# A change to a kernel

A Trainium2 kernel in Tile for eight cores. Each change is traced through the code before it is run; then its result is given, and at the end why.

## The inputs

From the reference program:

~~~python
D_MODEL = 1024
BATCH = 1
SEQ = 512
DEPTH = 2
N_BRANCH = 4
HEAD_DIM = 64
BRANCH_WIDTH = D_MODEL // N_BRANCH
N_HEADS = BRANCH_WIDTH // HEAD_DIM
NORM_EPS = 1e-6
RW_DECAY_LORA = 64
RW_AAA_LORA = 64
RW_GATE_LORA = 128
RW_DECAY_SCALE = 0.606531
RW_LN_EPS = 64e-5
SB_BLOCK = 128
RET_CHUNK = 128
RET_GN_EPS = 1e-5
ROPE_BASE = 10000.0
CONV_WIDTH = 31
CONV_LN_EPS = 1e-5
D_FF = 2816
N_EXPERTS = 8
TOP_K = 2
D_FF_EXPERT = 1408
MOE_BLOCK = 256
RW_IN = 3 * BRANCH_WIDTH + RW_DECAY_LORA + RW_AAA_LORA + RW_GATE_LORA
SB_IN = 3 * BRANCH_WIDTH
RET_IN = 4 * BRANCH_WIDTH
CONV_IN = 2 * BRANCH_WIDTH
N_IN = RW_IN + SB_IN + RET_IN + CONV_IN
MIX_SPLITS = [RW_IN, RW_IN + SB_IN, RW_IN + SB_IN + RET_IN]
RW_SPLITS = [BRANCH_WIDTH, 2 * BRANCH_WIDTH, 3 * BRANCH_WIDTH,
             3 * BRANCH_WIDTH + RW_DECAY_LORA, 3 * BRANCH_WIDTH + RW_DECAY_LORA + RW_AAA_LORA]
kernel_name = "hybrid_rwkv7_stickbreak_retnet_conformer_moe"
~~~

The reference program's inputs, by name, type and shape, before any split over the cores:

~~~text
x: bfloat16 [1, 512, 1024]
norm_mix: bfloat16 [2, 1024]
w_in: bfloat16 [2, 1024, 3328]
rw_mu: bfloat16 [2, 1024]
rw_w0: bfloat16 [2, 256]
rw_w2: bfloat16 [2, 64, 256]
rw_a0: bfloat16 [2, 256]
rw_a2: bfloat16 [2, 64, 256]
rw_g2: bfloat16 [2, 128, 256]
rw_k_k: bfloat16 [2, 256]
rw_k_a: bfloat16 [2, 256]
rw_r_k: bfloat16 [2, 4, 64]
rw_ln_w: bfloat16 [2, 256]
rw_ln_b: bfloat16 [2, 256]
sb_q_norm: bfloat16 [2, 64]
sb_k_norm: bfloat16 [2, 64]
ret_gn: bfloat16 [2, 256]
conv_dw: bfloat16 [2, 31, 256]
conv_b: bfloat16 [2, 256]
conv_ln_w: bfloat16 [2, 256]
conv_ln_b: bfloat16 [2, 256]
w_gate: bfloat16 [2, 4, 1024, 1024]
w_branch: bfloat16 [2, 4, 256, 1024]
w_out: bfloat16 [2, 1024, 1024]
norm_ffn: bfloat16 [2, 1024]
ffn_w1: bfloat16 [1, 1024, 2816]
ffn_w3: bfloat16 [1, 1024, 2816]
ffn_w2: bfloat16 [1, 2816, 1024]
router: bfloat16 [1, 1024, 8]
moe_w1: bfloat16 [1, 8, 1024, 1408]
moe_w3: bfloat16 [1, 8, 1024, 1408]
moe_w2: bfloat16 [1, 8, 1408, 1024]
~~~

## The kernel

This version passes the check below. Parts that the changes do not touch are left out, as marked.

~~~python
import numpy as np
import ml_dtypes
from concourse import mybir
import concourse.bass as bass
BF = mybir.dt.bfloat16
F32 = mybir.dt.float32
AF = mybir.ActivationFunctionType
OP = mybir.AluOpType
ALL = ("core_a", "core_b", "hbm")
GROUPS = [list(range(8))]
S = 512
D = 1024
# ... lines 13 to 24 left out
def _consts():
# ... lines 26 to 53 left out
    for r in range(8):
# ... lines 55 to 61 left out
        kk = np.arange(S)
# ... lines 63 to 74 left out
    ol = np.zeros((8, 128, 8), np.float32)
    for r in range(8):
        ol[r, :, :r] = 1
    c["onel"] = ol
# ... lines 79 to 94 stand in the diff
        def ps(shape=(128, 512), dt=F32, tag="po"):
            return PS.tile(list(shape), dt, name="bank_" + tag, tag=tag)
        def pr(shape=(128, 512), dt=F32):
            return ps(shape, dt, "pr")
        loads = {}
        def load(pool, name, shape, dt, src, eng=None, tag=None):
            t_ = pool.tile(list(shape), dt, name=name, tag=tag or name, bufs=2 if tag == "wi" else 1)
            loads[name] = (eng or nc.sync).dma_start(out=t_[:], in_=src)
            return t_
        def cload(name, dt, per_core=False):
            src = cd[name]
# ... lines 106 to 114 left out
        identb = cload("ident", BF)
        pcol = {}
        for nm in ("norm_mix", "norm_ffn"):
            t_ = CP.tile([128, 2, 8], BF, name="pb_" + nm)
            for l in range(2):
                (nc.sync if nm == "norm_mix" and l == 0 else nc.gpsimd).dma_start(
                    out=t_[:, l], in_=ins[nm][l].rearrange("(j p) -> p j", p=128))
            f_ = CP.tile([128, 2, 8], F32, name="pf_" + nm)
# ... lines 123 to 139 stand in the diff
            wi = WP.tile([128, 8, 1152], BF, name="wi", tag="wi", bufs=2)
            cols = [(0, 0, 64), (64, 256, 64), (128, 512, 64), (192, 1280, 64), (576, 2048, 64), (704, 1792, 64),
                    (832, 1024, 64), (896, 2560, 64), (960, 1536, 64), (1024, 2304, 64)]
            for dst, so, n in cols[:3]:
                nc.sync.dma_start(out=wi[:, :, dst:dst + n], in_=src[:, :, bass.ds(h64 + so, n)])
            nc.sync.dma_start(out=wi[:, :, 256:512], in_=src[:, :, 768:1024])
# ... lines 146 to 152 left out
            wc = WP.tile([128, 8, 2, 4, 32], BF, name="wc")
# ... lines 154 to 156 left out
        def load_params():
            def col(name, src, n, L=2, off=0, dyn=None, dst=None):
                t_ = CP.tile([128, L], BF, name="pb_" + name)
                a = src if dyn is None else src[:, bass.ds(dyn + off, n)]
                nc.gpsimd.dma_start(out=t_[0:n, :], in_=a.rearrange("l c -> c l"))
                f_ = CP.tile([128, L], F32, name="pf_" + name)
                V.tensor_copy(f_[0:n, :], t_[0:n, :])
                pcol[name] = f_
            mu = ins["rw_mu"]
            t_ = CP.tile([128, 4, 2], BF, name="pb_mu")
# ... lines 167 to 173 left out
            V.tensor_copy(muf[:], t_[:])
            omu = CP.tile([128, 4, 2], F32, name="omu")
            V.tensor_scalar(omu[:], muf[:], -1.0, 1.0, op0=OP.mult, op1=OP.add)
            pcol["mu"], pcol["omu"] = muf, omu
            for nm in ("rw_w0", "rw_a0", "rw_k_k", "rw_k_a", "rw_ln_w", "rw_ln_b", "ret_gn"):
                col(nm, ins[nm], 64, dyn=h64g)
# ... lines 180 to 186 stand in the diff
            V.tensor_scalar(ka[:], pcol["rw_k_a"][0:64], -0.5, 1.0, op0=OP.mult, op1=OP.add)
# ... lines 188 to 198 stand in the diff
            for l in range(2):
                for s in range(4):
                    st = (30 - s) % 4
                    n = 8 if s < 3 else 7
                    src = ins["conv_dw"][l][st:31:4, bass.ds(pidg * 32, 32)]
                    nc.gpsimd.dma_start(out=dwb[32 * s:32 * s + 32, l, 8 - n:8], in_=src.rearrange("m c -> c m"))
# ... lines 205 to 207 left out
        wi, wc = load_win(0)
# ... lines 209 to 212 left out
            g2 = WP.tile([128, 64], BF, name="rg2")
# ... lines 214 to 228 left out
        sel4 = CP.tile([128, 32], F32, name="sel4")
        V.tensor_copy(sel4[:], identb[:, 0:32])
        for s in range(1, 4):
            V.tensor_tensor(sel4[:], sel4[:], identb[:, 32 * s:32 * s + 32], op=OP.add)
        def load_merge(l):
            wg = WP.tile([128, 4, 8, 128], BF, name="wg")
# ... lines 235 to 245 stand in the diff
        mergew = load_merge(0)
        oneh = cload("oneh", F32, True)
        onel = cload("onel", F32, True)
# ... lines 249 to 258 left out
        def allgather(dst, src):
            with tc.collective(replica_groups=GROUPS, shared_outs=[dst[:]], sems=1) as cc:
                (rv,) = cc.sems
                inc = cc.remote_dma_broadcast_einops(dst[:], src[:], remote_sem=rv, repeat="R p f -> S p R f")
                cc.wait_inc(rv, inc, acquire=[dst[:]])
        def alltoall(dst, src):
            with tc.collective(replica_groups=GROUPS, shared_outs=[dst[:]], sems=1) as cc:
# ... lines 266 to 274 stand in the diff
        hT = hTp[:, :, 2:S + 2]
        zero1 = CP.tile([128, 1], F32, name="zero1")
        V.memset(zero1[:], 0.0)
        def first_norm():
            ss = P.tile([128, 4], F32, name="ss0")
            rs = P.tile([128, 4], F32, name="rs0")
# ... lines 281 to 288 stand in the diff
            for j in range(8):
                p_ = ps((128, 512), BF)
                for b in range(4):
                    T.transpose(p_[:, 128 * b:128 * b + 128], xs[:, b, 128 * j:128 * j + 128], identb[:])
                if j % 2:
                    A.activation(hT[:, j], p_[:], AF.Copy, scale=pcol["norm_mix"][:, 0, j:j + 1])
                else:
                    V.tensor_scalar(hT[:, j], p_[:], pcol["norm_mix"][:, 0, j:j + 1], None, op0=OP.mult)
            p_ = ps((128, 512), BF)
            xo = P.tile([128, 4, 128], BF, name="xo", tag="send")
            V.tensor_copy(xo[:], xt[:, :, bass.ds(pidv * 128, 128)])
# ... lines 300 to 330 stand in the diff
            pc = lambda n, p=64: pcol[n][0:p, l:l + 1]
            f4 = lambda a: a.rearrange("p c t -> p (c t)")
# ... lines 333 to 351 stand in the diff
                for j in range(8):
                    T.matmul(p_[0:m], lhsT=wi[:, j, c0:c0 + m], rhs=hT[:, j], start=(j == 0), stop=(j == 7))
                return p_
# ... lines 355 to 361 stand in the diff
                A.activation(e[0:n], p_[0:n, 2:258], AF.Copy, scale=pcol["omu"][0:n, idx, l:l + 1])
                V.scalar_tensor_tensor(o[0:n], p_[0:n, 1:257], pcol["mu"][0:n, idx, l:l + 1], e[0:n], op0=OP.mult, op1=OP.add)
                return o
            rk = shifted(projh(0), 128, 0, t256("rk", p=128))
            wa = shifted(projh(256), 128, 2, t256("wa", p=128))
            pqg = projq(832)
            psk = proj(192, 64)
            gg = shifted(projh(384), 128, 3, t256("gg", p=128))
            vv = shifted(projh(128, 64), 64, 1, P.tile([64, 256], BF, name="vv"))
            r_ = rk[0:64]
            k_ = t256("k_")
# ... lines 373 to 397 stand in the diff
                V.tensor_copy(tw2[:], wa[64:128])
                pz = pr()
                T.matmul(pz[0:64, 0:256], lhsT=w2t[0:64], rhs=tw[0:64], start=True, stop=True)
                T.matmul(pz[0:64, 256:512], lhsT=a2t[0:64], rhs=tw2[:], start=True, stop=True)
                lw = t256("lw")
                A.activation(lw[:], pz[0:64, 0:256], AF.Tanh, scale=0.5, bias=pc("rw_w0"))
                ta = t256("ta")
                A.activation(ta[:], pz[0:64, 256:512], AF.Tanh, scale=0.5, bias=pc("rw_a0"))
# ... lines 406 to 413 stand in the diff
                A.activation(Pi[:], L_[:], AF.Exp, scale=-1.0)
                Pp = t256("Pp")
                V.tensor_tensor(Pp[:], L_[:], lw[:], op=OP.subtract)
                A.activation(Pp[:], Pp[:], AF.Exp)
                km = t256("km")
                V.tensor_scalar(km[:], ta[:], pc("rw_k_a"), pc("omka"), op0=OP.mult, op1=OP.add)
# ... lines 420 to 434 left out
                mtx = P.tile([128, 4096], BF, name="mtx", tag="big2")
                MT = mtx[:, 0:1024].rearrange("p (c q t) -> p c q t", c=2, q=4)
                xm = mtx[:, 1024:2048].rearrange("p (q c t) -> p q c t", q=4, c=2)
                tok = mtx[:, 2048:2560].rearrange("p (c q t) -> p c q t", c=2, q=4)
# ... lines 439 to 442 left out
                for q in range(1):
                    V.tensor_tensor(xm[:, q], pX[:], invm[:, q].unsqueeze(1).to_broadcast([128, 2, 128]), op=OP.mult)
                for c in range(2):
                    cs = slice(128 * c, 128 * c + 128)
                    p_ = pr()
                    arc = ar[:, c].rearrange("p a t -> p (a t)")
# ... lines 449 to 454 stand in the diff
                X, Xt = xm[:, 0], xt16
                Ti, Tti = b2("Ti0"), b2("Tti0")
                V.tensor_tensor(f4(Ti[:]), f4(X), id4[:], op=OP.add)
                V.tensor_tensor(f4(Tti[:]), f4(Xt[:]), id4[:], op=OP.add)
                ptA = pr((128, 2, 4, 64), BF)
# ... lines 460 to 468 left out
                for q in range(3):
# ... lines 470 to 475 left out
                    if q < 2:
                        A.activation(Xn[:], pn[:], AF.Copy)
                        A.activation(Xtn[:], pnt[:], AF.Copy)
                        X, Xt = Xn, Xtn
# ... lines 480 to 510 left out
                gh = b2("gh")
# ... lines 512 to 531 left out
                allgather(sg, se)
                pe = pr((128, 2, 128))
                for c in range(2):
# ... lines 535 to 547 stand in the diff
                gate = t256("gate", BF)
                A.activation(gate[:], pbg[0:64, 256:512], AF.Copy)
                s0 = P.tile([64, 64], BF, name="s0")
                V.tensor_scalar(s0[:], sg[:, bass.ds((pidv // 2) * 2, 1), :].rearrange("p o k -> p (o k)"), flag[:], None, op0=OP.mult)
                psC = pr((128, 64))
# ... lines 553 to 569 stand in the diff
                om = mix[:, 0:1536].bitcast(F32)
                at = mix[:, 1536:2304]
                for q, (o, n, co) in enumerate(((0, 256, 0), (256, 512, 257))):
                    p_ = ps()
                    T.matmul(p_[:, 0:n], lhsT=qs[:, 128 * q:128 * q + 128], rhs=ks[:, 0:n], start=True, stop=False)
                    T.matmul(p_[:, 0:n], lhsT=identb[:], rhs=sbneg[:, o:o + n], start=False, stop=True)
# ... lines 576 to 580 left out
                rq2 = t256("rq2", p=128)
                V.tensor_tensor(rq2[:], prq[:, 0:256], rotq[:], op=OP.mult)
                rq = t256("rq", BF)
                V.tensor_tensor(rq[:], rq2[0:64], rq2[64:128], op=OP.add)
                prk = proj(576)
                rk2 = ring("sf", "rk2", [128, S])
# ... lines 587 to 614 stand in the diff
                        T.matmul(pvt[:, b], lhsT=hT[:, j, 128 * b:128 * b + 128], rhs=wi[:, j, 960:1088], start=(j == 0), stop=(j == 7))
                vt = mix[:, 3072:3584].rearrange("p (b c) -> p b c", b=4)
                A.activation(vt, pvt[:], AF.Copy)
                ptt = ps((128, 6, 128), BF)
                for j in range(6):
                    T.transpose(ptt[:, j], at[:, 128 * j:128 * j + 128], identb[:])
# ... lines 621 to 627 left out
                qoff = [0, 0, 128, 128]
                coff = [0, 256, 512, 640]
                qn = [256, 256, 128, 128]
                rs_ = mix[:, 2304:3072]
                for js, o, n in (((0, 1), 0, 512), ((2, 3), 512, 256)):
                    p_ = ps()
# ... lines 634 to 702 stand in the diff
            for i in range(4):
                p_ = ps()
                pv_ = p_[:].rearrange("p (k b i) -> p b k i", k=4, b=2)
                for h in range(4):
                    if i == 0:
                        T.matmul(p_[:].rearrange("p (b t) -> p b t", b=2), lhsT=wb[0:64, 0, h],
                                 rhs=rb[0:64, 2 * h:2 * h + 2, 0:256], start=(h == 0), stop=(h == 3))
                    elif i < 3:
                        base, c0 = ((64, 0), (0, 256))[i - 1]
# ... lines 712 to 722 left out
            G.tensor_tensor(mg[2][:], mg[2][:], mg[3][:], op=OP.add)
            mb = ring("b1", "mb", [128, S], BF)
            V.tensor_tensor(mb[:], mg[0][:], mg[2][:], op=OP.add)
            rm = P.tile([128, 8, S], BF, name="rm", tag="big0")
            allgather(rm, mb)
            p_ = ps()
# ... lines 729 to 739 stand in the diff
            hid = P.tile([128, nt, S], BF, name="hid", tag="hid")
            for f in range(nt):
                m = min(128, nf - 128 * f)
                p1, p3 = ps(), ps()
                for j in range(8):
                    T.matmul(p1[0:m], lhsT=w1[:, j, 128 * f:128 * f + m], rhs=hT[:, j], start=(j == 0), stop=(j == 7))
                for j in range(8):
                    T.matmul(p3[0:m], lhsT=w3[:, j, 128 * f:128 * f + m], rhs=hT[:, j], start=(j == 0), stop=(j == 7))
                th = ring("sf", "fth", [128, S])
# ... lines 749 to 761 left out
            rx = P.tile([128, 8, S], BF, name="rx", tag="big2")
            alltoall(rx, sx)
            p_ = ps()
            for r in range(8):
                T.matmul(p_[:], lhsT=identb[:], rhs=rx[:, r], start=(r == 0), stop=(r == 7))
            V.scalar_tensor_tensor(xown[:], p_[:], 0.5, xown[:], op0=OP.mult, op1=OP.add)
# ... lines 768 to 775 stand in the diff
                    T.matmul(pl[:, b], lhsT=xg[:, j, 128 * b:128 * b + 128], rhs=rt2[:, j], start=(j == 0), stop=(j == 7))
            for b in range(4):
# ... lines 778 to 785 stand in the diff
            lgl, lg, mx, le, ge = t48("lgl"), t48("lg"), t48("mx"), t48("le"), t48("ge")
            V.tensor_copy(lgl[:], pl[:, :, 8:16])
            V.tensor_tensor(lg[:], pl[:, :, 0:8], lgl[:], op=OP.add)
            V.tensor_tensor(le[:], lg[:], oneh[:].unsqueeze(1).to_broadcast([128, 4, 8]), op=OP.mult)
            lo = t4("lo")
# ... lines 791 to 801 left out
            for b in range(1, 4):
                T.matmul(pp[:, b:4], lhsT=onesb[:], rhs=selb[:, 0:4 - b], start=False, stop=(b == 3))
            for b in range(4):
                T.matmul(pp[:, 4:5], lhsT=onesb[:], rhs=selb[:, b:b + 1], start=(b == 0), stop=(b == 3))
            pos = t4("pos")
            V.scalar_tensor_tensor(pos[:], pp[:, 0:4], 1.0, sel[:], op0=OP.add, op1=OP.mult)
# ... lines 808 to 816 stand in the diff
            V.scalar_tensor_tensor(gt_[:], lo[:], 2.0, mx[:, :, 0], op0=OP.mult, op1=OP.subtract)
            V.tensor_tensor(gt_[:], gt_[:], mx[:, :, 1], op=OP.subtract)
            V.tensor_tensor(gt_[:], gt_[:], rs[:], op=OP.mult)
            A.activation(gt_[:], gt_[:], AF.Tanh, scale=0.5)
            V.tensor_scalar(gt_[:], gt_[:], 0.25, 0.25, op0=OP.mult, op1=OP.add)
            sx = P.tile([128, 8, S], BF, name="sx", tag="big0")
            gain = pcol["norm_ffn"]
            def experts(s0, n, first):
# ... lines 825 to 850 left out
                for t0, m in ms:
# ... lines 852 to 854 left out
                    g_ = ring("b1", "pgt", [128, S], BF)
                    V.tensor_copy(g_[0:m], p_[0:m])
                    pgt.append(g_)
                for f in range(nt):
# ... lines 859 to 862 left out
                    th = ring("sf", "mth", [128, n])
# ... lines 864 to 887 left out
            for s0 in range(CAP, S, CAP):
                with tc.If(rc > s0):
                    experts(s0, min(CAP, S - s0), False)
            rx = P.tile([128, 8, S], BF, name="rx", tag="big2")
            alltoall(rx, sx)
            p_ = ps()
            for r in range(8):
# ... lines 895 to 904 stand in the diff
        norm_from(send_x(), pcol["norm_ffn"][:, 0])
        ffn(fw1, fw3, fw2, 352)
        xg = send_x()
        mw1 = load(WP, "mw1", [128, 8, 1408], BF, ins["moe_w1"][0, 0].rearrange("(j p) c -> p j c", p=128))
        mw3 = load(WP, "mw3", [128, 8, 1408], BF, ins["moe_w3"][0, 0].rearrange("(j p) c -> p j c", p=128))
# ... lines 910 to 912 left out
        V.tensor_tensor(rtf[:], rt[:], pcol["norm_ffn"][:, 1].unsqueeze(2).to_broadcast([128, 8, 8]), op=OP.mult)
        V.tensor_copy(rt2[:, :, 0:8], rtf[:])
        V.tensor_tensor(rt2[:, :, 8:16], rtf[:], rt2[:, :, 0:8], op=OP.subtract)
        lastn = norm_from(xg, pcol["norm_mix"][:, 1])
        tc.add_manual_dep(loads["mw1"].ins, lastn.ins.name, mybir.DependencyInfo(mybir.DependencyClass.Sync, mybir.DependencyReason.DATA), reason="after the exchange")
# ... lines 918 to 924 stand in the diff
            for j in range(8):
                T.transpose(p_[:, 128 * j:128 * j + 128], xf[:, j, 128 * b:128 * b + 128], identb[:])
            if b % 2:
                A.activation(ot[:, b], p_[:], AF.Copy)
# ... lines 929 to 931 left out
~~~

## The check

Each version is built for the chip and then run in the instruction-level simulator with its race detector on. The run must end, and the outputs must be finite and agree with the reference within bounds. A version can fail by a data race, a semaphore race, a deadlock, NaN or inf, wrong values, a read of memory that it has not written, or a refusal by the build. The simulator fills memory that was never written with NaN and refuses most reads of bytes that still belong to an earlier tile. Tile gives a tile its slot at its first write; tiles of one tag take their slots in the order in which the code first writes them, while other ready work may be reordered; a deadlock over slots is found when the kernel is built.

## Change 1, to the kernel above

~~~diff
--- before.py
+++ after.py
@@ -79,16 +79,17 @@
     c["ltri"] = lt.astype(bf)
     c["iota"] = np.tile(np.arange(192, dtype=np.float32), (128, 1)).astype(bf)
     return c
-def kernel(tc, ins, outs, dbg=None):
+def kernel(tc, ins, outs):
     nc = tc.nc
     V, A, G, T = nc.vector, nc.scalar, nc.gpsimd, nc.tensor
     pid = nc.sync.partition_id()
     pidv = nc.vector.partition_id()
     h64 = (pid // 2) * 64
-    b64 = (pidv % 2) * 64
     pidg = nc.gpsimd.partition_id()
     h64g = (pidg // 2) * 64
-    b256 = (pidv % 2) * 256
+    pidt = nc.tensor.partition_id()
+    o64 = (pidt % 2) * 64
+    o256 = (pidt % 2) * 256
     cd = {k: nc.inline_tensor(v, name="cst_" + k) for k, v in _consts().items()}
     with tc.sbuf_pool(name="cst", bufs=1) as CP, tc.sbuf_pool(name="wt", bufs=1) as WP, \
             tc.sbuf_pool(name="act", bufs=1) as P, tc.psum_pool(name="ps", bufs=4) as PS:
@@ -123,17 +124,12 @@
             for l in range(2):
                 V.tensor_copy(f_[:, l], t_[:, l])
             pcol[nm] = f_
-        onesf = CP.tile([128, 128], F32, name="onesf")
+        onesf = CP.tile([128, 1], F32, name="onesf")
         V.memset(onesf[:], 1.0)
-        nhalf = CP.tile([128, 4], F32, name="nhalf")
+        nhalf = CP.tile([128, 8], F32, name="nhalf")
         V.memset(nhalf[:], -0.5)
         onesb = CP.tile([128, 128], BF, name="onesb")
         V.memset(onesb[:], 1.0)
-        epsc = {}
-        for nm, v in (("n6", 1e-6), ("rw", 64e-5), ("n5", 1e-5), ("one", 1.0), ("l12", 0.5 * float(np.log(1e12)))):
-            e = CP.tile([128, 1], F32, name="eps_" + nm)
-            V.memset(e[:], v)
-            epsc[nm] = e
         w_in = ins["w_in"]
         def load_win(l):
             src = w_in[l].rearrange("(j p) c -> p j c", p=128)
@@ -180,7 +176,9 @@
             col("rw_r_k", ins["rw_r_k"].rearrange("l h c -> l (h c)"), 64, dyn=h64g)
             col("sb_q_norm", ins["sb_q_norm"], 64)
             col("sb_k_norm", ins["sb_k_norm"], 64)
-            col("conv_b", ins["conv_b"], 32, dyn=pidg * 32)
+            cvb = CP.tile([1, 2, 32], BF, name="cvb")
+            nc.gpsimd.dma_start(out=cvb[:], in_=ins["conv_b"][:, bass.ds(pidg * 32, 32)].unsqueeze(0))
+            pcol["conv_b"] = cvb
             for nm in ("rw_w0", "rw_a0"):
                 V.tensor_scalar(pcol[nm][0:64], pcol[nm][0:64], 0.5, None, op0=OP.mult)
             ka = CP.tile([64, 2], F32, name="omka")
@@ -188,11 +186,11 @@
             V.tensor_scalar(pcol["rw_k_a"][0:64], pcol["rw_k_a"][0:64], 0.5, None, op0=OP.mult)
             pcol["omka"] = ka
             for nm in ("conv_ln_w", "conv_ln_b"):
-                t_ = CP.tile([32, 2, 8], BF, name="pb_" + nm)
+                t_ = CP.tile([64, 2, 4], BF, name="pb_" + nm)
                 for l in range(2):
-                    nc.gpsimd.dma_start(out=t_[:, l], in_=ins[nm][l].rearrange("(j p) -> p j", p=32))
-                f_ = CP.tile([32, 2, 8], F32, name="pf_" + nm)
-                V.tensor_copy(f_[:], t_[:])
+                    nc.gpsimd.dma_start(out=t_[:, l], in_=ins[nm][l].rearrange("(j p) -> p j", p=64))
+                f_ = CP.tile([64, 2, 4], F32, name="pf_" + nm)
+                V.tensor_scalar(f_[:], t_[:], 0.5, None, op0=OP.mult)
                 pcol[nm] = f_
             dwb = CP.tile([128, 2, 8], BF, name="dwb")
             V.memset(dwb[:], 0.0)
@@ -235,11 +233,8 @@
             for i in range(4):
                 nc.sync.dma_start(out=wg[:, i], in_=ins["w_gate"][l, i].rearrange("(j p) c -> p j c", p=128))
             wb = WP.tile([128, 4, 4, 128], BF, name="wb")
-            for i, base in ((0, 0), (1, 64), (2, 0)):
+            for i, base in ((0, 0), (1, 64), (2, 0), (3, 64)):
                 nc.sync.dma_start(out=wb[base:base + 64, i], in_=ins["w_branch"][l, i].rearrange("(h p) c -> p h c", p=64))
-            for g in range(2):
-                nc.sync.dma_start(out=wb[64 + 32 * g:96 + 32 * g, 3],
-                                  in_=ins["w_branch"][l, 3, 128 * g:128 * g + 128, :].rearrange("(j p) c -> p j c", p=32))
             wo = WP.tile([128, 8, 128], BF, name="wo")
             nc.sync.dma_start(out=wo[:], in_=ins["w_out"][l].rearrange("(j p) c -> p j c", p=128))
             return wg, wb, wo
@@ -266,9 +261,19 @@
                 (rv,) = cc.sems
                 inc = cc.remote_dma_broadcast_einops(dst[:], src[:], remote_sem=rv, rearrange="R p S f -> S p R f")
                 cc.wait_inc(rv, inc, acquire=[dst[:]])
-        def rsqrt_ps(out, pst, scale, eps_ap, tmp):
-            A.activation(tmp, pst, AF.Ln, scale=scale, bias=eps_ap)
-            A.activation(out, tmp, AF.Exp, scale=-0.5)
+        def rsqrt_cols(src, n, nm):
+            r = P.tile([128, n], F32, name=nm)
+            hi = P.tile([128, n], BF, name=nm + "h")
+            lo = P.tile([128, n], BF, name=nm + "l")
+            G.tensor_tensor(r[:], src, nhalf[:, 0:n], op=OP.pow)
+            V.tensor_copy(hi[:], r[:])
+            V.tensor_tensor(lo[:], r[:], hi[:], op=OP.subtract)
+            return hi, lo
+        def bcast(out, parts, i0, n, m):
+            for i in range(n):
+                for k, r in enumerate(parts):
+                    T.matmul(out[:, 128 * i:128 * i + 128], lhsT=r[:, i0 + i:i0 + i + 1].to_broadcast([128, m]), rhs=identb[:],
+                             start=(k == 0), stop=(k == len(parts) - 1))
         xown = P.tile([128, S], F32, name="xown")
         hTp = P.tile([128, 8, S + 2], BF, name="hTp")
         V.memset(hTp[:, :, 0:2], 0.0)
@@ -281,8 +286,8 @@
             junk = P.tile([128, D], BF, name="junk", tag="big1")
             for b in range(4):
                 A.activation(junk[:], xt[:, b], AF.Square, accum_out=ss[:, b:b + 1])
-            A.activation(rs[:], ss[:], AF.Ln, scale=1.0 / D, bias=epsc["n6"][:])
-            A.activation(rs[:], rs[:], AF.Exp, scale=-0.5)
+            V.tensor_scalar(rs[:], ss[:], 1.0 / D, 1e-6, op0=OP.mult, op1=OP.add)
+            G.tensor_tensor(rs[:], rs[:], nhalf[:, 0:4], op=OP.pow)
             xs = P.tile([128, 4, D], BF, name="xs", tag="big2")
             for b in range(4):
                 V.tensor_scalar(xs[:, b], xt[:, b], rs[:, b:b + 1], None, op0=OP.mult)
@@ -300,31 +305,32 @@
             for b in range(4):
                 T.transpose(p_[:, 128 * b:128 * b + 128], xo[:, b], identb[:])
             V.tensor_copy(xown[:], p_[:])
+        def row_rs(xg, nm):
+            ss = P.tile([128, 4], F32, name=nm + "s")
+            V.reduce_sum(ss[:], xg[:, :, S:S + 8].bitcast(F32).rearrange("p r b -> p b r"), axis=mybir.AxisListType.X)
+            V.tensor_scalar(ss[:], ss[:], 1.0 / D, 1e-6, op0=OP.mult, op1=OP.add)
+            rs = P.tile([128, 4], F32, name=nm)
+            G.tensor_tensor(rs[:], ss[:], nhalf[:, 0:4], op=OP.pow)
+            return rs
         def norm_from(xg, gain):
-            sq = P.tile([128, 8, S], BF, name="sq", tag="big1")
+            rs = row_rs(xg, "nrs")
+            rsb = P.tile([128, 4], BF, name="nrsb")
+            V.tensor_copy(rsb[:], rs[:])
             xs = P.tile([128, 8, S], BF, name="xg2", tag="big2")
-            pss = ps()
             for j in range(8):
-                if j % 2:
-                    V.tensor_tensor(sq[:, j], xg[:, j], xg[:, j], op=OP.mult)
-                else:
-                    A.activation(sq[:, j], xg[:, j], AF.Square)
-                T.matmul(pss[:], lhsT=onesb[:], rhs=sq[:, j], start=(j == 0), stop=(j == 7))
-                V.tensor_scalar(xs[:, j], xg[:, j], gain[:, j:j + 1], None, op0=OP.mult)
-            lnt = ring("sf", "lnt", [128, S])
-            table_b()
+                V.tensor_scalar(xs[:, j], xg[:, j, 0:S], gain[:, j:j + 1], None, op0=OP.mult)
+            pb = pr()
+            bcast(pb, (rsb,), 0, 4, 128)
             rr = ring("b1", "rr", [128, S], BF)
-            rsqrt_ps(rr[:], pss[:], 1.0 / D, epsc["n6"][:], lnt[:])
+            A.activation(rr[:], pb[:], AF.Copy)
             for j in range(8):
                 last = V.tensor_tensor(hT[:, j], xs[:, j], rr[:], op=OP.mult)
             return last
-        RB = {"rf": 10, "sf": 5, "b1": 6, "rb": 12}
+        RB = {"rf": 10, "sf": 4, "b1": 6, "rb": 12}
         def ring(tag, name, shape, dt=F32):
             return P.tile(list(shape), dt, name=name, tag=tag, bufs=RB[tag])
         def t256(name, dt=F32, p=64, n=256):
             return ring("rf" if dt == F32 else "rb", name, [p, n], dt)
-        def table_b():
-            A.preload_act_table_set("natural_log_exp_and_others")
         def layer(l):
             w2t, a2t, g2t = lora
             wg, wb, wo = mergew
@@ -333,19 +339,27 @@
             v2 = lambda t_: t_.rearrange("p (c t) -> p c t", c=2)
             send = P.tile([128, S], BF, name="send", tag="send")
             mix = P.tile([128, 5632], BF, name="mix", tag="hid")
-            hx = P.tile([128, 8, 516], BF, name="hx", tag="big1")
-            hh = hx[:, :, 0:258]
-            hq = hx[:, :, 258:514]
-            for g in range(2):
-                V.tensor_copy(hh[:, 4 * g:4 * g + 4], hTp[:, 4 * g:4 * g + 4, bass.ds(b256, 258)])
-            for g in range(2):
-                for j in range(4 * g, 4 * g + 4):
-                    V.tensor_copy(hq[:, j].rearrange("p (k i) -> p k i", k=4),
-                                  hT[:, j].rearrange("p (k i) -> p k i", k=4)[:, :, bass.ds(b64, 64)])
+            def groupnorm(src, eps, nm, pool):
+                st = P.tile([128, 2, 6], F32, name=nm + "st")
+                mv = P.tile([128, 2, 2], F32, name=nm + "mv")
+                rs = P.tile([128, 2], F32, name=nm + "rs")
+                for c in range(2):
+                    V.bn_stats(st[:, c], src[:, c])
+                for c in range(2):
+                    V.bn_aggr(mv[:, c], st[:, c])
+                V.tensor_scalar(rs[:], mv[:, :, 1], eps, None, op0=OP.add)
+                G.tensor_tensor(rs[:], rs[:], nhalf[:, 0:2], op=OP.pow)
+                yn = ring("rb", nm, [128, 2, 64], BF)
+                for c in range(2):
+                    V.tensor_scalar(yn[:, c], src[:, c], mv[:, c, 0:1], rs[:, c:c + 1], op0=OP.subtract, op1=OP.mult)
+                pT = pool((128, 256), BF)
+                for c in range(2):
+                    T.transpose(pT[0:64, 128 * c:128 * c + 128], yn[:, c], identb[:])
+                return pT
             def projh(c0, m=128):
                 p_ = pr()
                 for j in range(8):
-                    T.matmul(p_[0:m, 0:258], lhsT=wi[:, j, c0:c0 + m], rhs=hh[:, j], start=(j == 0), stop=(j == 7))
+                    T.matmul(p_[0:m, 0:258], lhsT=wi[:, j, c0:c0 + m], rhs=hTp[:, j, bass.ds(o256, 258)], start=(j == 0), stop=(j == 7))
                 return p_
             def proj(c0, m=128):
                 p_ = ps()
@@ -355,7 +369,8 @@
             def projq(c0):
                 p_ = ps()
                 for j in range(8):
-                    T.matmul(p_[:, 0:256], lhsT=wi[:, j, c0:c0 + 128], rhs=hq[:, j], start=(j == 0), stop=(j == 7))
+                    T.matmul(p_[:, 0:256].rearrange("p (k i) -> p k i", k=4), lhsT=wi[:, j, c0:c0 + 128],
+                             rhs=hT[:, j].rearrange("p (k i) -> p k i", k=4)[:, :, bass.ds(o64, 64)], start=(j == 0), stop=(j == 7))
                 return p_
             def shifted(p_, n, idx, o):
                 e = t256("sh", p=128)
@@ -373,25 +388,26 @@
             V.tensor_copy(k_[:], rk[64:128])
             kk0 = t256("kk0")
             V.tensor_scalar(kk0[:], k_[:], pc("rw_k_k"), None, op0=OP.mult)
-            nsq = ring("sf", "nsq", [64, 512])
-            A.activation(nsq[:, 256:512], kk0[:], AF.Square)
-            A.activation(nsq[:, 0:256], pqg[0:64, 0:256], AF.Square)
-            ksq = ring("sf", "ksq", [64, 512])
-            A.activation(ksq[:], psk[0:64], AF.Square)
-            pn1 = pr()
-            T.matmul(pn1[0:64], lhsT=onesf[0:64, 0:64], rhs=nsq[:], start=True, stop=True)
-            pn2 = pr()
-            T.matmul(pn2[0:64], lhsT=onesf[0:64, 0:64], rhs=ksq[:], start=True, stop=True)
-            nrm = ring("sf", "nrm", [128, 512])
-            V.tensor_scalar(nrm[0:64, 0:256], pn1[0:64, 0:256], 1.0 / 64, 1e-6, op0=OP.mult, op1=OP.add)
-            V.tensor_scalar(nrm[0:64, 256:512], pn1[0:64, 256:512], 1e-24, 1e12, op0=OP.max, op1=OP.mult)
-            V.tensor_scalar(nrm[64:128], pn2[0:64], 1.0 / 64, 1e-6, op0=OP.mult, op1=OP.add)
-            A.activation(nrm[:], nrm[:], AF.Ln)
-            last_b = A.activation(nrm[:], nrm[:], AF.Exp, scale=-0.5)
+            ksq0 = t256("ksq0")
+            A.activation(ksq0[:], kk0[:], AF.Square)
+            pn1 = pr((128, 8))
+            for c in range(2):
+                T.matmul(pn1[:, c:c + 1], lhsT=ksq0[:, 128 * c:128 * c + 128], rhs=onesf[0:64, 0:1], start=True, stop=True)
+            ss1 = P.tile([128, 2], F32, name="ss1")
+            V.tensor_scalar(ss1[:], pn1[:, 0:2], 1e-24, None, op0=OP.max)
+            rkk1 = rsqrt_cols(ss1[:], 2, "rs1")
             sbx = P.tile([128, 2048], F32, name="sbx", tag="big0")
             qs = sbx[0:64, 0:256]
             ks = sbx[0:64, 256:768]
-            with tc.issue_after(last_b.ins):
+            rgt = t256("rgt")
+            qsq = t256("qsq")
+            A.activation(qsq[:], pqg[0:64, 0:256], AF.Square)
+            ksq = ring("sf", "ksq", [64, 512])
+            A.activation(ksq[:], psk[0:64], AF.Square)
+            A.activation(qs, pqg[0:64, 0:256], AF.Copy, scale=pc("sb_q_norm"))
+            A.activation(rgt[:], pqg[64:128, 0:256], AF.Copy)
+            V.tensor_scalar(ks, psk[0:64], pc("sb_k_norm"), None, op0=OP.mult)
+            if True:
                 tw = t256("tw", BF)
                 tw2 = t256("tw2", BF)
                 A.activation(tw[0:64], wa[0:64], AF.Tanh)
@@ -406,8 +422,10 @@
                 V.tensor_scalar(lw[:], lw[:], -0.5 * 0.606531, -0.5 * 0.606531, op0=OP.mult, op1=OP.add)
                 L_ = t256("L_")
                 V.tensor_tensor_scan(L_[:], scanm[:], lw[:], 0.0, op0=OP.mult, op1=OP.add)
+                pkb = pr()
+                bcast(pkb[0:64], rkk1, 0, 2, 64)
                 kk = t256("kk")
-                V.scalar_tensor_tensor(kk[:], kk0[:], 1e6, nrm[0:64, 256:512], op0=OP.mult, op1=OP.mult)
+                V.tensor_tensor(kk[:], kk0[:], pkb[0:64, 0:256], op=OP.mult)
                 Pc = t256("Pc")
                 A.activation(Pc[:], L_[:], AF.Exp)
                 Pi = t256("Pi")
@@ -449,6 +467,31 @@
                     T.matmul(p_[:, 0:256], lhsT=be[:, cs], rhs=arc, start=True, stop=True)
                     T.matmul(p_[:, 256:512], lhsT=ke[:, cs], rhs=arc, start=True, stop=True)
                     V.tensor_tensor(MT[:, c].rearrange("p a t -> p (a t)"), p_[:], mask4[:], op=OP.mult)
+                pa_, pb_ = ps(), ps()
+                for k, p_ in ((1, pb_), (0, pa_)):
+                    for j in range(8):
+                        T.matmul(p_[:], lhsT=wc[:, j, k].rearrange("p s c -> p (s c)"), rhs=hT[:, j], start=(j == 0), stop=(j == 7))
+                th = ring("b1", "cth", [128, S], BF)
+                A.activation(th[:], pb_[:], AF.Tanh, scale=0.5)
+                u0 = ring("b1", "u0", [128, S], BF)
+                V.scalar_tensor_tensor(u0[:], th[:], 1.0, pa_[:], op0=OP.add, op1=OP.mult)
+                u4 = P.tile([128, 32 + S], BF, name="u4")
+                G.memset(u4[:], 0.0)
+                for s in range(4):
+                    G.tensor_copy(u4[32 * s:32 * s + 32, 32 + s:32 + S], u0[32 * s:32 * s + 32, 0:S - s])
+                dwl = P.tile([128, 8, 32], BF, name="dwl")
+                for m in range(8):
+                    G.tensor_scalar(dwl[:, m], sel4[:], pcol["dw"][:, l, 7 - m:8 - m], None, op0=OP.mult)
+                pcv = ps((128, 8, 32))
+                for s in range(8):
+                    for m in range(8):
+                        o = 32 - 4 * m + 64 * s
+                        T.matmul(pcv[0:64, s], lhsT=u4[:, o:o + 64], rhs=dwl[:, m], start=(m == 0), stop=False)
+                    T.matmul(pcv[0:64, s], lhsT=onesb[0:1, 0:64], rhs=pcol["conv_b"][:, l], start=False, stop=True)
+                cu = P.tile([64, 8, 32], BF, name="cu")
+                A.activation(cu[:], pcv[0:64], AF.Copy)
+                cr = P.tile([64, 8, 32], BF, name="cr")
+                alltoall(cr, cu)
                 b2 = lambda nm: ring("rb", nm, [128, 2, 128], BF)
                 xt16 = b2("xt16")
                 V.tensor_tensor(xt16[:], MT[:, :, 0], v2(bd16[:]), op=OP.mult)
@@ -535,13 +578,13 @@
                     T.matmul(pe[0:64, c], lhsT=gh[:, c, 0:64], rhs=MT[:, c, 1], start=True, stop=True)
                 E = P.tile([64, 2, 128], BF, name="E")
                 V.tensor_tensor(E[:], pe[0:64], ar[:, :, 1], op=OP.add)
-                rkk = t256("rkk")
+                rkk = t256("rkk", BF)
                 V.scalar_tensor_tensor(rkk[:], r_, pc("rw_r_k"), kp[:], op0=OP.mult, op1=OP.mult)
                 tg = t256("tg", BF, p=128)
                 A.activation(tg[:], gg[:], AF.Tanh, scale=0.5)
                 V.tensor_scalar(tg[:], tg[:], 0.5, 0.5, op0=OP.mult, op1=OP.add)
                 pbg = pr()
-                T.matmul(pbg[0:64, 0:256], lhsT=onesf[0:64, 0:64], rhs=rkk[:], start=True, stop=True)
+                T.matmul(pbg[0:64, 0:256], lhsT=onesb[0:64, 0:64], rhs=rkk[:], start=True, stop=True)
                 T.matmul(pbg[0:64, 256:512], lhsT=g2t[:], rhs=tg[:], start=True, stop=True)
                 bon = t256("bon")
                 V.tensor_tensor(bon[:], pbg[0:64, 0:256], vb, op=OP.mult)
@@ -553,17 +596,51 @@
                 T.matmul(psC[0:64], lhsT=phi[:, 0], rhs=s0[:], start=True, stop=True)
                 s1 = P.tile([64, 64], BF, name="s1")
                 V.scalar_tensor_tensor(s1[:], psC[0:64], pend[:, 0:1], st1f[:], op0=OP.mult, op1=OP.add)
-                py = pr((128, 2, 128))
-                for c in range(2):
-                    T.matmul(py[0:64, c], lhsT=tok[:, c, 1], rhs=MT[:, c, 3], start=True, stop=False)
-                    T.matmul(py[0:64, c], lhsT=gh[:, c, 64:128], rhs=MT[:, c, 1], start=False, stop=False)
-                    T.matmul(py[0:64, c], lhsT=(s0, s1)[c][:], rhs=E[:, c], start=False, stop=True)
-                yr = mtx[0:64, 2560:3584].bitcast(F32)
-                ylast = A.activation(yr[:, 0:256], f4(py[0:64]), AF.Copy)
-                V.scalar_tensor_tensor(qs, pqg[0:64, 0:256], pc("sb_q_norm"), nrm[0:64, 0:256], op0=OP.mult, op1=OP.mult)
-                V.scalar_tensor_tensor(ks, psk[0:64], pc("sb_k_norm"), nrm[64:128], op0=OP.mult, op1=OP.mult)
-                rgt = t256("rgt")
-                V.tensor_copy(rgt[:], pqg[64:128, 0:256])
+                py = pr((128, 2, 64))
+                for c in range(2):
+                    T.matmul(py[:, c], lhsT=MT[:, c, 3], rhs=tok[:, c, 1], start=True, stop=False)
+                    T.matmul(py[:, c], lhsT=MT[:, c, 1], rhs=gh[:, c, 64:128], start=False, stop=False)
+                    T.matmul(py[:, c], lhsT=E[:, c], rhs=(s0, s1)[c][:], start=False, stop=True)
+                bg = t256("bg")
+                V.scalar_tensor_tensor(bg[:], bon[:], pc("rw_ln_b"), gate[:], op0=OP.add, op1=OP.mult)
+                glw = t256("glw")
+                V.tensor_scalar(glw[:], gate[:], pc("rw_ln_w"), None, op0=OP.mult)
+                pyT = groupnorm(py, 64e-5, "gy", pr)
+                V.tensor_tensor(glw[:], pyT[0:64, 0:256], glw[:], op=OP.mult)
+                V.tensor_tensor(send[0:64, 0:256], glw[:], bg[:], op=OP.add)
+                cst = P.tile([64, 6], F32, name="cst")
+                cmv = P.tile([64, 2], F32, name="cmv")
+                crf = cr[:].rearrange("p r c -> p (r c)")
+                V.bn_stats(cst[:], crf)
+                V.bn_aggr(cmv[:], cst[:])
+                crs = P.tile([64, 1], F32, name="crs")
+                V.tensor_scalar(crs[:], cmv[:, 1:2], 1e-5, None, op0=OP.add)
+                G.tensor_tensor(crs[:], crs[:], nhalf[0:64, 0:1], op=OP.pow)
+                cn = t256("cn", BF)
+                V.tensor_scalar(cn[:], crf, cmv[:, 0:1], crs[:], op0=OP.subtract, op1=OP.mult)
+                pct = ps((128, 4, 64), BF)
+                for q in range(4):
+                    T.transpose(pct[0:64, q], cn[:, 64 * q:64 * q + 64], identb[0:64, 0:64])
+                ch = ring("rf", "ch", [64, 4, 64])
+                V.tensor_tensor(ch[:], pct[0:64], pcol["conv_ln_w"][:, l].unsqueeze(2).to_broadcast([64, 4, 64]), op=OP.mult)
+                V.tensor_tensor(ch[:], ch[:], pcol["conv_ln_b"][:, l].unsqueeze(2).to_broadcast([64, 4, 64]), op=OP.add)
+                cth = ring("rf", "cth2", [64, 4, 64])
+                A.activation(cth[:], ch[:], AF.Tanh)
+                V.scalar_tensor_tensor(send[64:128, 256:512].rearrange("p (q f) -> p q f", q=4), cth[:], 1.0, ch[:], op0=OP.add, op1=OP.mult)
+                pn2 = ps((128, 8))
+                for c in range(2):
+                    T.matmul(pn2[:, c:c + 1], lhsT=qsq[:, 128 * c:128 * c + 128], rhs=onesf[0:64, 0:1], start=True, stop=True)
+                for c in range(4):
+                    T.matmul(pn2[:, 2 + c:3 + c], lhsT=ksq[:, 128 * c:128 * c + 128], rhs=onesf[0:64, 0:1], start=True, stop=True)
+                ss2 = P.tile([128, 6], F32, name="ss2")
+                V.tensor_scalar(ss2[:], pn2[:, 0:6], 1.0 / 64, 1e-6, op0=OP.mult, op1=OP.add)
+                rqk = rsqrt_cols(ss2[:], 6, "rs2")
+                pqb = ps()
+                bcast(pqb[0:64], rqk, 0, 2, 64)
+                V.tensor_tensor(qs, qs, pqb[0:64, 0:256], op=OP.mult)
+                pkb2 = ps()
+                bcast(pkb2[0:64], rqk, 2, 4, 64)
+                V.tensor_tensor(ks, ks, pkb2[0:64], op=OP.mult)
                 C = sbx[:, 768:1538]
                 V.memset(C[:, 256:257], 1.0)
                 V.memset(C[:, 769:770], 1.0)
@@ -587,28 +664,6 @@
                 V.tensor_tensor(rk2[:], prk[:], rot[:], op=OP.mult)
                 rkr = ring("b1", "rkr", [64, S], BF)
                 V.tensor_tensor(rkr[:], rk2[0:64], rk2[64:128], op=OP.add)
-                pa_, pb_ = ps(), ps()
-                for k, p_ in ((1, pb_), (0, pa_)):
-                    for j in range(8):
-                        T.matmul(p_[:], lhsT=wc[:, j, k].rearrange("p s c -> p (s c)"), rhs=hT[:, j], start=(j == 0), stop=(j == 7))
-                th = ring("b1", "cth", [128, S], BF)
-                A.activation(th[:], pb_[:], AF.Tanh, scale=0.5)
-                u0 = ring("b1", "u0", [128, S], BF)
-                V.scalar_tensor_tensor(u0[:], th[:], 1.0, pa_[:], op0=OP.add, op1=OP.mult)
-                u4 = P.tile([128, 32 + S], BF, name="u4")
-                G.memset(u4[:], 0.0)
-                for s in range(4):
-                    V.tensor_copy(u4[32 * s:32 * s + 32, 32 + s:32 + S], u0[32 * s:32 * s + 32, 0:S - s])
-                dwl = P.tile([128, 8, 32], BF, name="dwl")
-                for m in range(8):
-                    G.tensor_scalar(dwl[:, m], sel4[:], pcol["dw"][:, l, 7 - m:8 - m], None, op0=OP.mult)
-                pcv = ps()
-                for m in range(8):
-                    T.matmul(pcv[0:32], lhsT=dwl[:, m], rhs=u4[:, 32 - 4 * m:32 - 4 * m + S], start=(m == 0), stop=(m == 7))
-                cu = ring("b1", "cu", [32, S], BF)
-                A.activation(cu[:], pcv[0:32], AF.Identity, bias=pcol["conv_b"][0:32, l:l + 1])
-                cr = P.tile([32, 8, 64], BF, name="cr")
-                alltoall(cr, cu[:].rearrange("p (s f) -> p s f", s=8))
                 pvt = ps((128, 4, 128))
                 for b in range(4):
                     for j in range(8):
@@ -634,69 +689,25 @@
                     for j in js:
                         T.matmul(p_[:, coff[j] % 512:coff[j] % 512 + qn[j]], lhsT=rkr[:, 128 * j:128 * j + 128], rhs=rq[:, qoff[j]:256], start=True, stop=True)
                     V.tensor_tensor(rs_[:, o:o + n], p_[:, 0:n], retd[:, o:o + n], op=OP.mult)
-                pro = ps()
+                pro = ps((128, 2, 64))
                 for j in range(4):
-                    T.matmul(pro[0:64, qoff[j]:256], lhsT=vt[:, j, 64:128], rhs=rs_[:, coff[j]:coff[j] + qn[j]], start=(j == 0), stop=(j == 3))
-                A.activation(yr[:, 256:512], pro[0:64, 0:256], AF.Copy)
+                    T.matmul(pro[:, 1], lhsT=rs_[:, coff[j] + qn[j] - 128:coff[j] + qn[j]], rhs=vt[:, j, 64:128], start=(j == 0), stop=(j == 3))
+                for j in range(2):
+                    T.matmul(pro[:, 0], lhsT=rs_[:, coff[j]:coff[j] + 128], rhs=vt[:, j, 64:128], start=(j == 0), stop=(j == 1))
                 tgt = t256("tgt")
                 A.activation(tgt[:], rgt[:], AF.Tanh, scale=0.5)
                 V.scalar_tensor_tensor(tgt[:], tgt[:], 1.0, rgt[:], op0=OP.add, op1=OP.mult)
                 V.tensor_scalar(tgt[:], tgt[:], pc("ret_gn"), 0.5, op0=OP.mult, op1=OP.mult)
+                prT = groupnorm(pro, 1e-5, "gr", ps)
+                V.tensor_tensor(send[0:64, 256:512], prT[0:64, 0:256], tgt[:], op=OP.mult)
                 gts = []
                 for i in range(4):
                     p_ = ps()
                     for j in range(8):
                         T.matmul(p_[:], lhsT=wg[:, i, j], rhs=hT[:, j], start=(j == 0), stop=(j == 7))
                     g_ = mix[:, 3584 + 512 * i:4096 + 512 * i]
-                    glast = A.activation(g_, p_[:], AF.Tanh, scale=0.5)
+                    A.activation(g_, p_[:], AF.Tanh, scale=0.5)
                     gts.append(g_)
-                pm = ps()
-                for r in range(8):
-                    T.matmul(pm[0:32, 0:64], lhsT=onesb[0:32, 0:32], rhs=cr[:, r], start=(r == 0), stop=(r == 7))
-                cm = P.tile([32, 64], F32, name="cm")
-                V.tensor_scalar(cm[:], pm[0:32, 0:64], -1.0 / 256, None, op0=OP.mult)
-                cc_ = ring("sf", "cc_", [32, 8, 64])
-                V.tensor_tensor(cc_[:], cr[:], cm[:].unsqueeze(1).to_broadcast([32, 8, 64]), op=OP.add)
-                csq = ring("sf", "csq", [32, 8, 64])
-                A.activation(csq[:], cc_[:], AF.Square)
-                pv2 = ps()
-                for r in range(8):
-                    T.matmul(pv2[0:32, 0:64], lhsT=onesf[0:32, 0:32], rhs=csq[:, r], start=(r == 0), stop=(r == 7))
-                pm2 = pr()
-                T.matmul(pm2[0:64, 256:512], lhsT=onesf[0:64, 0:64], rhs=yr[:, 256:512], start=True, stop=True)
-                T.matmul(pm2[0:64, 0:256], lhsT=onesf[0:64, 0:64], rhs=yr[:, 0:256], start=True, stop=True)
-                yc = ring("sf", "yc", [64, 512])
-                V.scalar_tensor_tensor(yc[:], pm2[0:64], -1.0 / 64, yr, op0=OP.mult, op1=OP.add)
-                ysq = ring("sf", "ysq", [64, 512])
-                sqi = A.activation(ysq[:], yc[:], AF.Square)
-                pv3 = pr()
-                T.matmul(pv3[0:64], lhsT=onesf[0:64, 0:64], rhs=ysq[:], start=True, stop=True)
-            with tc.issue_after(sqi.ins), tc.issue_after(glast.ins):
-                table_b()
-                crs = P.tile([32, 64], F32, name="crs")
-                A.activation(crs[:], pv2[0:32, 0:64], AF.Ln, scale=1.0 / 256, bias=epsc["n5"][0:32])
-                A.activation(crs[:], crs[:], AF.Exp, scale=-0.5)
-                V.tensor_tensor(cc_[:], cc_[:], crs[:].unsqueeze(1).to_broadcast([32, 8, 64]), op=OP.mult)
-                V.tensor_tensor(cc_[:], cc_[:], pcol["conv_ln_w"][:, l].unsqueeze(2).to_broadcast([32, 8, 64]), op=OP.mult)
-                V.tensor_tensor(cc_[:], cc_[:], pcol["conv_ln_b"][:, l].unsqueeze(2).to_broadcast([32, 8, 64]), op=OP.add)
-                cth = ring("sf", "cth2", [32, 8, 64])
-                V.tensor_scalar(cth[:], cc_[:], -1.0, 40.0, op0=OP.mult, op1=OP.min)
-                A.activation(cth[:], cth[:], AF.Exp)
-                A.activation(cth[:], cth[:], AF.Ln, bias=epsc["one"][0:32])
-                A.activation(cth[:], cth[:], AF.Exp, scale=-1.0)
-                for g in range(2):
-                    V.tensor_tensor(send[64 + 32 * g:96 + 32 * g, 256:512].rearrange("p (j f) -> p j f", j=4),
-                                    cc_[:, 4 * g:4 * g + 4], cth[:, 4 * g:4 * g + 4], op=OP.mult)
-                A.activation(ysq[:, 0:256], pv3[0:64, 0:256], AF.Ln, scale=1.0 / 64, bias=epsc["rw"][0:64])
-                A.activation(ysq[:, 256:512], pv3[0:64, 256:512], AF.Ln, scale=1.0 / 64, bias=epsc["n5"][0:64])
-                A.activation(ysq[:], ysq[:], AF.Exp, scale=-0.5)
-                V.tensor_tensor(yc[:], yc[:], ysq[:], op=OP.mult)
-                V.tensor_scalar(yc[:, 0:256], yc[:, 0:256], pc("rw_ln_w"), pc("rw_ln_b"), op0=OP.mult, op1=OP.add)
-                V.tensor_tensor(yc[:, 0:256], yc[:, 0:256], bon[:], op=OP.add)
-                V.tensor_tensor(send[0:64, 0:256], yc[:, 0:256], gate[:], op=OP.mult)
-                V.tensor_tensor(send[0:64, 256:512], yc[:, 256:512], tgt[:], op=OP.mult)
-            if dbg == "send" and l == 0:
-                return send
             rb = P.tile([128, 8, S], BF, name="rb", tag="big0")
             allgather(rb, send)
             mg = []
@@ -729,11 +740,20 @@
             for j in range(8):
                 T.matmul(p_[:], lhsT=wo[:, j], rhs=rm[:, j], start=(j == 0), stop=(j == 7))
             V.scalar_tensor_tensor(xown[:], p_[:], 0.5, xown[:], op0=OP.mult, op1=OP.add)
-        def send_x():
-            xb = ring("b1", "xb", [128, S], BF)
-            V.tensor_copy(xb[:], xown[:])
-            xg = P.tile([128, 8, S], BF, name="xg", tag="big0")
-            allgather(xg, xb)
+        def send_x(final=False):
+            n = S if final else S + 8
+            xb = P.tile([128, S + 8], BF, name="xb")
+            if not final:
+                sq = ring("b1", "xsq", [128, S], BF)
+                A.activation(sq[:], xown[:], AF.Square)
+                p_ = pr((128, 4))
+                for b in range(4):
+                    T.matmul(p_[:, b:b + 1], lhsT=sq[:, 128 * b:128 * b + 128], rhs=onesb[:, 0:1], start=True, stop=True)
+            V.tensor_copy(xb[:, 0:S], xown[:])
+            if not final:
+                V.tensor_copy(xb[:, S:S + 8].bitcast(F32), p_[:])
+            xg = P.tile([128, 8, n], BF, name="xg", tag="big0")
+            allgather(xg, xb[:, 0:n])
             return xg
         def ffn(w1, w3, w2, nf):
             nt = (nf + 127) // 128
@@ -768,8 +788,7 @@
         CAP = 192
         def moe(xg, rt2, w1, w3, w2):
             xtok = P.tile([128, 4, D], BF, name="xtok", tag="big1")
-            ss = P.tile([128, 4], F32, name="mss")
-            junk = P.tile([128, D], BF, name="mjunk", tag="big2")
+            rs = row_rs(xg, "mrs")
             pl = pr((128, 4, 16))
             for b in range(4):
                 for j in range(8):
@@ -778,8 +797,10 @@
                 p_ = ps((128, 1024), BF)
                 for j in range(8):
                     T.transpose(p_[:, 128 * j:128 * j + 128], xg[:, j, 128 * b:128 * b + 128], identb[:])
-                V.tensor_copy(xtok[:, b], p_[:])
-                A.activation(junk[:], p_[:], AF.Square, accum_out=ss[:, b:b + 1])
+                if b % 2:
+                    A.activation(xtok[:, b], p_[:], AF.Copy)
+                else:
+                    V.tensor_copy(xtok[:, b], p_[:])
             t4 = lambda nm, dt=F32: P.tile([128, 4], dt, name=nm)
             t48 = lambda nm: P.tile([128, 4, 8], F32, name=nm)
             bc = lambda a: a.unsqueeze(2).to_broadcast([128, 4, 8])
@@ -808,9 +829,6 @@
             V.tensor_scalar(pos[:], pos[:], -1.0, None, op0=OP.add)
             cnt = P.tile([128, 1], mybir.dt.int32, name="cnt")
             V.tensor_copy(cnt[:], pp[:, 4:5])
-            rs = t4("mrs")
-            V.tensor_scalar(rs[:], ss[:], 1.0 / D, 1e-6, op0=OP.mult, op1=OP.add)
-            G.tensor_tensor(rs[:], rs[:], nhalf[:], op=OP.pow)
             for b in range(4):
                 V.max(mx[:, b], lg[:, b])
             gt_ = t4("gt_")
@@ -895,10 +913,7 @@
                 T.matmul(p_[:], lhsT=identb[:], rhs=rx[:, r], start=(r == 0), stop=(r == 7))
             V.tensor_tensor(xown[:], xown[:], p_[:], op=OP.add)
         first_norm()
-        r = layer(0)
-        if dbg == "send":
-            nc.sync.dma_start(out=outs[0][0, 0:128, 0:512], in_=r[:])
-            return
+        layer(0)
         wi, wc = load_win(1)
         lora = load_lora(1)
         mergew = load_merge(1)
@@ -918,7 +933,7 @@
         layer(1)
         mw2 = load(WP, "mw2", [128, 11, D], BF, ins["moe_w2"][0, 0].rearrange("(j p) c -> p j c", p=128), tag="wi")
         moe(send_x(), rt2, mw1, mw3, mw2)
-        xf = send_x()
+        xf = send_x(True)
         ot = P.tile([128, 4, D], BF, name="ot", tag="big1")
         for b in range(4):
             p_ = ps((128, 1024), BF)
~~~

### Trace

**Step 1. Hunks in order.**
- Signature and ids: `b64`, `b256` go; `pidt`, `o64`, `o256` come, on the tensor engine. `onesf` shrinks to `[128, 1]`, `nhalf` grows to 8 columns, `epsc` goes.
- Parameters: `conv_b` becomes a `[1, 2, 32]` BF row; `conv_ln_*` become `[64, 2, 4]`, halved. `wb` branch 3 is loaded in 64-row blocks.
- Helpers: `rsqrt_cols`, `bcast`, `row_rs`, `groupnorm`; `norm_from` reads sums carried in `xg[:, :, S:S+8]`. Ring `sf` goes from 5 to 4; `rf` stays 10.
- Layer: `hx` goes; the projections read `hTp`/`hT` at a register offset. The key norm uses `ksq0`; `qsq` and `rgt` are now written early, from tag `rf`. The conv block moves up with a new all-to-all shape. `py` and `pro` are token-major; `rkk` becomes BF.
- Tail: `send_x(final)`, MoE `rs` from `row_rs`, debug exits removed.

**Step 2. Register-offset operands.** `hTp[:, j, bass.ds(o256, 258)]`: o256 is 0 or 256, ending at 258 or 514, and hTp has 514 columns. For `projq`, o64 is 0 or 64 within rows of 128, giving 4 x 64 = 256 outputs. In range.

**Step 3. Do broadcast and norm give the right numbers?** `bcast` computes out[m, t] = sum over p of r[p, i] * ident[p, t] = r[t, i]. Each column block finishes its start/stop pair before the next `first_mm`, so the bit clearing over the whole bank (the Trainium skill's PSUM page) erases no open sum. In `send_x`, `p_[t, b]` is the sum of squares of token 128b+t over one core's 128 features; `row_rs` adds eight of them. The bitcast region starts at byte 1024 with row pitch 1040, both multiples of 4. Values agree.

**Step 4. Conv.** o = 32 - 4m + 64s: for s=0, m=7 it is 4; for s=7, m=0 it is 480, ending at 544 = 32 + S. The bias matmul has K=1 on partition 0 for both operands. `pcv` takes 8 x 32 x 4 = 1024 bytes, one bank. After the exchange, `cr[t, r, c]` holds 256 channels of 64 tokens; channel 64q+p matches `(j p)` with p=64 and the new `wb[64:128, 3]`. Halved gain and bias give (x/2)(1 + tanh(x/2)), which is SiLU. The GpSimd copies into `u4` stay within their own partitions. Nothing wrong here.

**Step 5. Token-major products.** `py[:, c]` = MT.T @ tok + MT.T @ gh + E.T @ s is the transpose of the old product. For `pro`, j=0 uses columns 128:256 for the second half, and j=2 starts at 512 with its only 128. `(bon + ln_b) * gate + yn * ln_w * gate` is the old expression expanded. Shapes agree.

**Step 6. Does tag `rf` still fit its 10 slots?** `ring("rf" if dt == F32 else "rb", ...)`: every F32 `t256` takes one of 10. First writes in code order are:
sh, rk, sh, wa, sh, gg, sh, k_, kk0, ksq0, qsq, rgt, lw, ta, L_, kk, Pc, Pi, Pp, km.
`vv` has its own tag, and `tw`/`tw2` are `rb`.

The first ten fill the ring. The four `sh` tiles are released once `shifted` has read them, so `qsq`, `rgt`, `lw`, `ta` get slots. `wa` (after `tw`, `tw2`), `ksq0` (after `pn1`) and `kk0` (after `kk`) are released too. `L_` and `kk` therefore fit.

At `Pc` the earlier live tiles are rk, gg, k_, qsq, rgt, lw, ta, L_, kk: nine. `Pc` is the tenth. `Pi` then finds the ring full.

**Step 7. Can any of those ten be released before `Pi` and `Pp` are written?**
- `lw`, `L_`: read by `V.tensor_tensor(Pp[:], L_[:], lw[:], ...)`, which needs the slot for `Pp`.
- `ta`: read by the write of `km`, which follows `Pp` in the tag.
- `rgt`: read through `tgt`, both by the tanh that first writes it and by the product; `tgt` is a much later `rf` tile.
- `gg`: read by `A.activation(tg[:], gg[:], ...)`. `tg` is an `rb` tile whose first write must follow `xt16`, `Ti0`, `Tti0` and `gh`; `xt16` reads `MT`, built from `be`, `ke` and `ar`.
- `rk`: `r_` is read by `rkk`, now an `rb` tile behind the same ones.
- `qsq`: read by the `pn2` matmuls. `pn2` follows `pct` in tag `po`; `pct` is first written from `cn`; `cn` is an `rb` tile behind `xt16`, `gh` and `gy`. Again behind `MT`.

The lines that build `be`, `ke`, `kp` and `ar` are left out. By the recurrence, the modified key is `k_` times `km`, the removal vector is `kk` times `Pp`, and `ke` is the modified key times `Pi`. On that reading `k_`, `kk` and `Pi` stay live past `Pp`.

**Step 8. Count at `Pp`, granting `Pc` the kindest case.** If the unseen reads of `Pc` need only `rk`, they can run early and hand its slot to `Pi`. Then rk, gg, k_, qsq, rgt, lw, ta, L_, kk, Pi hold all ten. `Pp` needs an eleventh, and each holder waits for `Pp` or for something after it. That is a cycle over slots.

The same count in the passing code: `qsq` was the `sf` tile `nsq`, and `rgt` was written after `ylast`. At `Pp` it had rk, gg, k_, lw, ta, L_, kk, Pc, Pi plus `Pp` = 10, an exact fit. The change adds two long-lived tiles and leaves `"rf": 10`.

**Step 9. Other rings and space.** In `sf` the only visible early holder is now `ksq`, so 4 suffices on the printed lines. `po` is eased, since `pqg` and `psk` are released early. SBUF shrinks: one `sf` slot of 2048 bytes and the wide `onesf` go, against `xb` at 1040 and 128 more in `big0`. Left-out uses of `onesf` or `epsc` cannot be judged.

**Step 10. Weighing.** The arithmetic holds everywhere it could be followed. A fault is in `rf`: `qsq` and `rgt` pin two slots across the decay chain while their readers sit behind it. Reordering does not help, because first writes within a tag keep code order. The build should report a slot deadlock before anything runs. The remaining doubt is in the left-out lines that read `k_`, `kk` and `Pi`.

Verdict before the run: it deadlocks (chance of passing: 10 in 100).

### Result

The version deadlocked.

~~~text
concourse.bass_interp.DeadlockException: Deadlock detected!
Tile Pp_496 (needed by I-497, InstTensorTensor from kernel.py::434) is waiting for a slot of tag 'rf' of pool 'act' (bufs=10); all of that tag's slots are held by L__483, Pi_494, gg_428, k__445, kk_490, lw_478, qsq_464, rgt_463, rk_384, ta_480.
Tile rg2_1155 (needed by I-1158, InstDMACopy from kernel.py::214) is waiting for a slot of tag 'rg2' (without tag= or offset=, a tile's tag is its name) of pool 'wt' (bufs=1); all of that tag's slots are held by rg2_244.
Tile wg_1159 (needed by I-1160, InstDMACopy from kernel.py::234) is waiting for a slot of tag 'wg' (without tag= or offset=, a tile's tag is its name) of pool 'wt' (bufs=1); all of that tag's slots are held by wg_273.
Tile wb_1164 (needed by I-1165, InstDMACopy from kernel.py::237) is waiting for a slot of tag 'wb' (without tag= or offset=, a tile's tag is its name) of pool 'wt' (bufs=1); all of that tag's slots are held by wb_278.
Tile wo_1169 (needed by I-1170, InstDMACopy from kernel.py::239) is waiting for a slot of tag 'wo' (without tag= or offset=, a tile's tag is its name) of pool 'wt' (bufs=1); all of that tag's slots are held by wo_283.
Tile mw2_2153 (needed by I-2154, InstDMACopy from kernel.py::103) is waiting for a slot of tag 'wi' of pool 'wt' (bufs=2); all of that tag's slots are held by wi_1130, wi_139.
If the tiles on a line above must be live at the same time, raise bufs= for their tag or give some of them another tag.
Core 0, ins I-498, InstActivation from kernel.py::435 deadlocked waiting for instruction I-497, InstTensorTensor from kernel.py::434 to complete in instruction I-498
Core 0, ins I-500, InstTensorScalarPtr from kernel.py::437 deadlocked waiting for instruction I-497, InstTensorTensor from kernel.py::434 to start in instruction I-500
Core 0, ins I-502, InstTensorTensor from kernel.py::439 deadlocked waiting for instruction I-500, InstTensorScalarPtr from kernel.py::437 to complete in instruction I-502
[cut]
~~~

## Why change 1 failed

Another version passed the same check. Against the failing version:

~~~diff
--- before.py
+++ after.py
@@ -307,7 +307,7 @@
             V.tensor_copy(xown[:], p_[:])
         def row_rs(xg, nm):
             ss = P.tile([128, 4], F32, name=nm + "s")
-            V.reduce_sum(ss[:], xg[:, :, S:S + 8].bitcast(F32).rearrange("p r b -> p b r"), axis=mybir.AxisListType.X)
+            V.reduce_sum(ss[:], xg[:, :, S:S + 8].rearrange("p r (k b) -> p b r k", k=2), axis=mybir.AxisListType.XY)
             V.tensor_scalar(ss[:], ss[:], 1.0 / D, 1e-6, op0=OP.mult, op1=OP.add)
             rs = P.tile([128, 4], F32, name=nm)
             G.tensor_tensor(rs[:], ss[:], nhalf[:, 0:4], op=OP.pow)
@@ -399,9 +399,9 @@
             sbx = P.tile([128, 2048], F32, name="sbx", tag="big0")
             qs = sbx[0:64, 0:256]
             ks = sbx[0:64, 256:768]
-            rgt = t256("rgt")
-            qsq = t256("qsq")
-            A.activation(qsq[:], pqg[0:64, 0:256], AF.Square)
+            qsq = sbx[0:64, 1540:1796]
+            rgt = P.tile([64, 256], BF, name="rgt")
+            A.activation(qsq, pqg[0:64, 0:256], AF.Square)
             ksq = ring("sf", "ksq", [64, 512])
             A.activation(ksq[:], psk[0:64], AF.Square)
             A.activation(qs, pqg[0:64, 0:256], AF.Copy, scale=pc("sb_q_norm"))
@@ -751,7 +751,8 @@
                     T.matmul(p_[:, b:b + 1], lhsT=sq[:, 128 * b:128 * b + 128], rhs=onesb[:, 0:1], start=True, stop=True)
             V.tensor_copy(xb[:, 0:S], xown[:])
             if not final:
-                V.tensor_copy(xb[:, S:S + 8].bitcast(F32), p_[:])
+                V.tensor_copy(xb[:, S:S + 4], p_[:])
+                V.tensor_tensor(xb[:, S + 4:S + 8], p_[:], xb[:, S:S + 4], op=OP.subtract)
             xg = P.tile([128, 8, n], BF, name="xg", tag="big0")
             allgather(xg, xb[:, 0:n])
             return xg
~~~

The message's first line names `Pp_496`; the other waiting tiles it lists are later weight loads. Tag `rf` has 10 slots, held by `L_`, `Pi`, `gg`, `k_`, `kk`, `lw`, `qsq`, `rgt`, `rk` and `ta`. The change adds two long-lived holders with `rgt = t256("rgt")` and `qsq = t256("qsq")`, while `RB` keeps `"rf": 10`.

`qsq` is read only by the `pn2` matmuls. `pn2` follows `pct` in its tag, `pct` is written from `cn`, and `cn` is a BF `rb` tile written after `xt16`, which reads `MT`. `rgt` is read through `tgt`, a later `rf` tile. First writes within a tag keep code order, so neither can be released before `Pp`. `lw` and `L_` are read by `V.tensor_tensor(Pp[:], L_[:], lw[:], op=OP.subtract)`, and `ta` by `km`, which follows `Pp`. Each of these holders thus waits on `Pp` or later.

In the passing kernel the query squares lived in `nsq` of tag `sf`, and `rgt` was first written after `ylast`, so both slots were free here.

The repair cures it: `qsq` moves to `sbx[0:64, 1540:1796]`, clear of `C` at 768:1538, and `rgt` gets its own tag. Without those two, eight tiles hold slots and `Pp` is the ninth. The rule is the settled Tile slot order; the message lists the holders.

On a chip. The build stops while the instructions are being ordered, so no program exists and nothing reaches a chip.

The trace in hindsight. The forecast was right, with the right cause. Steps 6 to 8 decided it; the ten holders step 8 lists are exactly the message's ten.

Step 8's "`Pp` = 10, an exact fit" for the passing code counts `Pc` as held. The message lists no `Pc` among the holders, so its slot had been released; by the same reading the passing count is likely 8 held plus `Pp`, 9. The verdict is unaffected, since two more make 10 held.

The liveness of `k_`, `kk` and `Pi`, and the link from `MT` back to `Pp` on which `qsq`, `gg` and `rk` depend, rested on left-out lines; the message confirms that all six were held. The granted early release of `Pc` is confirmed too. The other version passed with the layout and arithmetic of steps 2, 4 and 5 unchanged. It also sends the sums of step 3 as two bf16 parts in place of the F32 bitcast; those lines use no `rf` tile, and neither run tests the bitcast.

To carry over. When a change moves a tile's first write earlier, or moves a tile into a shared ring, count the tag's live tiles at each first write that follows, and trace each holder's last reader through slot order in the other tags.
